# Hand-synchronised rewrite of the batched x·yᵀ kernel: per-engine streams, explicit semaphores, and a hardware loop on the tensor engine

A Trainium2 kernel in Tile, reviewed for correctness before it was run.

## The reference

~~~python
import numpy as np
def setup_inputs():
    batch, n_heads, seq_t, seq_s, channels = 8, 12, 512, 512, 64
    return {
        "x": np.random.randn(batch, n_heads, seq_t, channels).astype(np.float32),
        "y": np.random.randn(batch, n_heads, seq_s, channels).astype(np.float32),
    }
def reference(x: np.ndarray, y: np.ndarray) -> np.ndarray:
    return np.einsum('bhtc,bhsc->bhts', x, y).astype(np.float32)
import numpy as _np_drawn
_drawn = setup_inputs
def setup_inputs():
    _np_drawn.random.seed(105514959)
    return _drawn()
~~~

## The kernel before

This version passed the check below.

~~~python
from contextlib import ExitStack
import concourse.bass as bass
import concourse.tile as tile
from concourse import bass_utils, mybir
from concourse._compat import with_exitstack
from concourse.masks import make_identity
@with_exitstack
def kernel_body(
    ctx: ExitStack,
    tc: tile.TileContext,
    x: bass.AP,
    y: bass.AP,
    out: bass.AP,
):
    nc = tc.nc
    B, H, T, C = x.shape
    _, _, S, _ = y.shape
    P = 128
    G = 4
    Q = P // G
    R = T // Q
    NG = B * H // G
    K = R // 2
    fp32 = mybir.dt.float32
    bf16 = mybir.dt.bfloat16
    assert C * 2 == P and S == T and R == 16
    xv = x.rearrange("b h t c -> (b h t c)").rearrange("(g p n) -> g p n", p=P, n=R * C)
    yv = y.rearrange("b h t c -> (b h t c)").rearrange("(g p n) -> g p n", p=P, n=R * C)
    ov = out.rearrange("b h t s -> (b h t s)").rearrange("(g p n) -> g p n", p=P, n=R * S)
    const = ctx.enter_context(tc.tile_pool(name="const", bufs=1))
    lpool = ctx.enter_context(tc.tile_pool(name="lpool", bufs=6))
    bpool = ctx.enter_context(tc.tile_pool(name="bpool", bufs=2))
    tpool = ctx.enter_context(tc.tile_pool(name="tpool", bufs=2))
    opool = ctx.enter_context(tc.tile_pool(name="opool", bufs=4))
    ptpool = ctx.enter_context(tc.tile_pool(name="ptpsum", bufs=2, space=bass.MemoryType.PSUM))
    pmpool = ctx.enter_context(tc.tile_pool(name="pmpsum", bufs=3, space=bass.MemoryType.PSUM))
    loaded = {}
    def load(g):
        xs = lpool.tile([P, R * C], fp32)
        ys = lpool.tile([P, R * C], fp32)
        nc.sync.dma_start(ys, yv[g])
        nc.sync.dma_start(xs, xv[g])
        loaded[g] = (xs, ys)
    for g in range(6):
        load(g)
    ident = const.tile([P, P], bf16)
    make_identity(nc, ident)
    def prepare(g, made):
        xs, ys = loaded.pop(g)
        yb = bpool.tile([P, R, 2, C], bf16)
        nc.gpsimd.tensor_copy(
            yb, ys.rearrange("p (r c) -> p r c", c=C).unsqueeze(2).to_broadcast([P, R, 2, C])
        )
        xb = bpool.tile([P, R * C], bf16)
        nc.gpsimd.tensor_copy(xb, xs)
        if g + 6 < NG:
            load(g + 6)
        yield
        yT = tpool.tile([P, G * Q, R], bf16)
        xT = tpool.tile([P, K, P], bf16)
        for half in range(2):
            pt = ptpool.tile([P, K, P], bf16)
            for k in range(K):
                nc.tensor.transpose(
                    pt[:, k, :], yb[:, half * K + k].rearrange("p a c -> p (a c)"), ident
                )
            dst = yT[:, :, half * K:(half + 1) * K].rearrange("p n k -> p k n")
            if half == 0:
                nc.vector.tensor_copy(dst, pt)
            else:
                nc.scalar.activation(dst, pt, mybir.ActivationFunctionType.Copy)
            yield
        pt = ptpool.tile([P, K, P], bf16)
        for k in range(K):
            nc.tensor.transpose(pt[:, k, :], xb[:, k * P:(k + 1) * P], ident)
        nc.vector.tensor_copy(xT, pt)
        made[g] = (xT, yT.rearrange("p n k -> p (n k)"))
        yield
    made = {}
    for _ in prepare(0, made):
        pass
    for g in range(NG):
        xT, yT = made.pop(g)
        steps = prepare(g + 1, made) if g + 1 < NG else iter(())
        ot = opool.tile([P, R, S], fp32)
        edge = g == 0 or g == NG - 1
        for k in range(K):
            if k % 2 == 0:
                next(steps, None)
            pm = pmpool.tile([P, 2, S], fp32)
            for h in range(G):
                for par in range(2):
                    nc.tensor.matmul(
                        pm[h * Q:(h + 1) * Q, par, :],
                        xT[par * C:(par + 1) * C, k, h * Q:(h + 1) * Q],
                        yT[par * C:(par + 1) * C, h * S:(h + 1) * S],
                        start=True, stop=True,
                    )
            if k % 2 == 0:
                nc.scalar.activation(ot[:, 2 * k:2 * k + 2, :], pm, mybir.ActivationFunctionType.Copy)
            else:
                nc.vector.tensor_copy(ot[:, 2 * k:2 * k + 2, :], pm)
            if edge and k % 2 == 1:
                a, b = (2 * k - 2) * S, (2 * k + 2) * S
                nc.sync.dma_start(ov[g][:, a:b], ot.rearrange("p r s -> p (r s)")[:, a:b])
        if not edge:
            nc.sync.dma_start(ov[g], ot.rearrange("p r s -> p (r s)"))
_INS = ['x', 'y']
_OUTS = [((8, 12, 512, 512), 'float32')]
def kernel(**inputs):
    import numpy as _np
    import concourse.bacc as _bacc
    import concourse.tile as _tile
    from concourse import mybir as _mybir
    from concourse.bass_utils import run_bass_kernel_spmd as _run
    nc = _bacc.Bacc("TRN2", target_bir_lowering=False, num_devices=1)
    arrays, args = {}, []
    for name in _INS:
        a = _np.ascontiguousarray(inputs[name])
        if a.dtype.kind in "iu":
            a = a.astype(_np.int64)
        arrays[f"in_{name}_dram"] = a
        args.append(nc.dram_tensor(f"in_{name}_dram", a.shape, _mybir.dt.from_np(a.dtype), kind="ExternalInput").ap())
    for i, (shape, dtype) in enumerate(_OUTS):
        dt = _mybir.dt.from_np(_np.dtype(dtype))
        args.append(nc.dram_tensor(f"out_{i}_dram", shape, dt, kind="ExternalOutput").ap())
    with _tile.TileContext(nc) as tc:
        kernel_body(tc, *args)
    r = _run(nc, [arrays], core_ids=[0])
    got = tuple(r.results[0][f"out_{i}_dram"] for i in range(len(_OUTS)))
    return got[0]
~~~

## The change

The rewrite replaces automatic scheduling with one critical section in which each engine has its own instruction stream and every dependency is an explicit semaphore. Buffers become fixed rings: six load slots, two transpose slots, four output slots, two transpose PSUM banks and three two-bank product buffers. The tensor engine's stream becomes a loop of four trips over a body of six groups. It uses semaphores that it consumes by decrementing, while the other engines stay unrolled and count upward. The arithmetic and layouts are meant to match the earlier version.

~~~diff
--- before.py
+++ after.py
@@ -2,9 +2,8 @@
 import concourse.bass as bass
 import concourse.tile as tile
 from concourse import bass_utils, mybir
 from concourse._compat import with_exitstack
-from concourse.masks import make_identity
 @with_exitstack
 def kernel_body(
     ctx: ExitStack,
     tc: tile.TileContext,
@@ -20,92 +19,182 @@
     Q = P // G
     R = T // Q
     NG = B * H // G
     K = R // 2
+    BODY = 6
+    NL = 6
+    NO = 4
+    NT = 2
     fp32 = mybir.dt.float32
     bf16 = mybir.dt.bfloat16
-    assert C * 2 == P and S == T and R == 16
+    COPY = mybir.ActivationFunctionType.Copy
+    assert C * 2 == P and S == T and R == 16 and NG % BODY == 0
     xv = x.rearrange("b h t c -> (b h t c)").rearrange("(g p n) -> g p n", p=P, n=R * C)
     yv = y.rearrange("b h t c -> (b h t c)").rearrange("(g p n) -> g p n", p=P, n=R * C)
     ov = out.rearrange("b h t s -> (b h t s)").rearrange("(g p n) -> g p n", p=P, n=R * S)
-    const = ctx.enter_context(tc.tile_pool(name="const", bufs=1))
-    lpool = ctx.enter_context(tc.tile_pool(name="lpool", bufs=6))
-    bpool = ctx.enter_context(tc.tile_pool(name="bpool", bufs=2))
-    tpool = ctx.enter_context(tc.tile_pool(name="tpool", bufs=2))
-    opool = ctx.enter_context(tc.tile_pool(name="opool", bufs=4))
-    ptpool = ctx.enter_context(tc.tile_pool(name="ptpsum", bufs=2, space=bass.MemoryType.PSUM))
-    pmpool = ctx.enter_context(tc.tile_pool(name="pmpsum", bufs=3, space=bass.MemoryType.PSUM))
-    loaded = {}
-    def load(g):
-        xs = lpool.tile([P, R * C], fp32)
-        ys = lpool.tile([P, R * C], fp32)
-        nc.sync.dma_start(ys, yv[g])
-        nc.sync.dma_start(xs, xv[g])
-        loaded[g] = (xs, ys)
-    for g in range(6):
-        load(g)
-    ident = const.tile([P, P], bf16)
-    make_identity(nc, ident)
-    def prepare(g, made):
-        xs, ys = loaded.pop(g)
-        yb = bpool.tile([P, R, 2, C], bf16)
-        nc.gpsimd.tensor_copy(
-            yb, ys.rearrange("p (r c) -> p r c", c=C).unsqueeze(2).to_broadcast([P, R, 2, C])
-        )
-        xb = bpool.tile([P, R * C], bf16)
-        nc.gpsimd.tensor_copy(xb, xs)
-        if g + 6 < NG:
-            load(g + 6)
-        yield
-        yT = tpool.tile([P, G * Q, R], bf16)
-        xT = tpool.tile([P, K, P], bf16)
-        for half in range(2):
-            pt = ptpool.tile([P, K, P], bf16)
+    sb = ctx.enter_context(tc.tile_pool(name="sb", bufs=1))
+    ps = ctx.enter_context(tc.tile_pool(name="ps", bufs=1, space=bass.MemoryType.PSUM))
+    ident = sb.tile([P, P], bf16)
+    xs = sb.tile([P, NL, R * C], fp32)
+    ys = sb.tile([P, NL, R * C], fp32)
+    xb = sb.tile([P, NT, R * C], bf16)
+    yb = sb.tile([P, NT, R, 2, C], bf16)
+    xT = sb.tile([P, NT, K, P], bf16)
+    yT = sb.tile([P, NT, G * Q, R], bf16)
+    ot = sb.tile([P, NO, R, S], fp32)
+    pt = ps.tile([P, 2, K, P], bf16)
+    pm = ps.tile([P, 3, 2, S], fp32)
+    sem = {}
+    def S_(name):
+        if name not in sem:
+            sem[name] = tc.alloc_semaphore(name)
+        return sem[name]
+    def store_cuts(g):
+        n = 4 if g in (0, NG - 1) else 1
+        return [(i * R // n, (i + 1) * R // n) for i in range(n)]
+    landed = [0] * NG
+    for g in range(NG):
+        landed[g] = 16 * sum(len(store_cuts(i)) for i in range(g % NO, g + 1, NO))
+    with tc.tile_critical():
+        for name in ("ident", "yb0", "yb1", "xb0", "xb1", "T", "y0", "y1", "x", "ma", "mv", "oa", "ov"):
+            S_(name)
+        for i in range(NL):
+            S_(f"ldx{i}"), S_(f"ldy{i}")
+        for i in range(NO):
+            S_(f"st{i}")
+        for i in range(2):
+            S_(f"pt{i}")
+        for i in range(3):
+            S_(f"pm{i}")
+        def load(g):
+            i = g % NL
+            if g >= NL:
+                nc.sync.wait_ge(S_("y1"), g - NL + 1)
+                nc.sync.wait_ge(S_("x"), g - NL + 1)
+            nc.sync.dma_start(ys[:, i], yv[g]).then_inc(S_(f"ldy{i}"), 16)
+            nc.sync.dma_start(xs[:, i], xv[g]).then_inc(S_(f"ldx{i}"), 16)
+        for g in range(NL):
+            load(g)
+        done = 0
+        for g in range(NG):
+            o = ot[:, g % NO].rearrange("p r s -> p (r s)")
+            for a, b in store_cuts(g):
+                done += 1
+                nc.sync.wait_ge(S_("oa"), done)
+                nc.sync.wait_ge(S_("ov"), done)
+                nc.sync.dma_start(ov[g][:, a * S:b * S], o[:, a * S:b * S]).then_inc(S_(f"st{g % NO}"), 16)
+            if g + NL < NG:
+                load(g + NL)
+        for g in range(NG - NO, NG):
+            nc.sync.wait_ge(S_(f"st{g % NO}"), landed[g])
+        nc.gpsimd.memset(ident, 0.0).then_inc(S_("ident"), 1)
+        nc.gpsimd.wait_ge(S_("ident"), 1)
+        nc.gpsimd.affine_select(
+            out=ident, in_=ident, compare_op=mybir.AluOpType.not_equal, fill=1.0, base=0,
+            pattern=[[-1, P]], channel_multiplier=1,
+        ).then_inc(S_("ident"), 1)
+        for g in range(NG):
+            i, t = g % NL, g % NT
+            nc.gpsimd.wait_ge(S_(f"ldy{i}"), 16 * (g // NL + 1))
+            if g >= NT:
+                nc.gpsimd.wait_ge(S_("y1"), g - NT + 1)
+            nc.gpsimd.tensor_copy(
+                yb[:, t], ys[:, i].rearrange("p (r c) -> p r c", c=C).unsqueeze(2).to_broadcast([P, R, 2, C])
+            ).then_inc(S_(f"yb{t}"), 1)
+            nc.gpsimd.wait_ge(S_(f"ldx{i}"), 16 * (g // NL + 1))
+            if g >= NT:
+                nc.gpsimd.wait_ge(S_("x"), g - NT + 1)
+            nc.gpsimd.tensor_copy(xb[:, t], xs[:, i]).then_inc(S_(f"xb{t}"), 1)
+        nc.gpsimd.wait_ge(S_("y1"), NG - NT + 1)
+        nc.gpsimd.sem_inc(S_(f"yb{NG % NT}"), 1)
+        nc.gpsimd.wait_ge(S_("x"), NG - NT + 1)
+        nc.gpsimd.sem_inc(S_(f"xb{NG % NT}"), 1)
+        pe = nc.tensor
+        def take(name, n=1):
+            pe.wait_ge(S_(name), n)
+            pe.sem_inc(S_(name), -n)
+        def transposes(src, bank, signal):
+            take(f"pt{bank}")
             for k in range(K):
-                nc.tensor.transpose(
-                    pt[:, k, :], yb[:, half * K + k].rearrange("p a c -> p (a c)"), ident
+                ins = pe.transpose(pt[:, bank, k], src(k), ident)
+            ins.then_inc(S_(signal), 1)
+        def prepare(i):
+            t = i % NT
+            take(f"yb{t}")
+            for half in range(2):
+                transposes(
+                    lambda k: yb[:, t, half * K + k].rearrange("p a c -> p (a c)"),
+                    (3 * i + half) % 2, f"y{half}",
                 )
-            dst = yT[:, :, half * K:(half + 1) * K].rearrange("p n k -> p k n")
-            if half == 0:
-                nc.vector.tensor_copy(dst, pt)
+                yield
+            take(f"xb{t}")
+            transposes(lambda k: xb[:, t, k * P:(k + 1) * P], (3 * i + 2) % 2, "x")
+            yield
+        pe.wait_ge(S_("ident"), 2)
+        for i in range(2):
+            pe.sem_inc(S_(f"pt{i}"), 1)
+        for i in range(3):
+            pe.sem_inc(S_(f"pm{i}"), 1)
+        for _ in prepare(0):
+            pass
+        with pe.Fori(0, NG // BODY):
+            for i in range(BODY):
+                t = i % NT
+                steps = prepare(i + 1)
+                take("T", 3)
+                for k in range(K):
+                    if k in (1, 3, 5):
+                        next(steps)
+                    m = (i * K + k) % 3
+                    take(f"pm{m}")
+                    for h in range(G):
+                        for par in range(2):
+                            ins = pe.matmul(
+                                pm[h * Q:(h + 1) * Q, m, par, :],
+                                xT[par * C:(par + 1) * C, t, k, h * Q:(h + 1) * Q],
+                                yT[par * C:(par + 1) * C, t, h * Q:(h + 1) * Q].rearrange("c n k -> c (n k)"),
+                                start=True, stop=True,
+                            )
+                    ins.then_inc(S_("ma" if k % 2 == 0 else "mv"), 1)
+        def copy(eng, dst, src):
+            if eng is nc.scalar:
+                return eng.activation(dst, src, COPY)
+            return eng.tensor_copy(dst, src)
+        def evacuate(eng, g, j):
+            t, bank = g % NT, (3 * g + j) % 2
+            eng.wait_ge(S_(("y0", "y1", "x")[j]), g + 1)
+            if j < 2:
+                dst, src = yT[:, t, :, j * K:(j + 1) * K], pt[:, bank].rearrange("p k n -> p n k")
             else:
-                nc.scalar.activation(dst, pt, mybir.ActivationFunctionType.Copy)
-            yield
-        pt = ptpool.tile([P, K, P], bf16)
-        for k in range(K):
-            nc.tensor.transpose(pt[:, k, :], xb[:, k * P:(k + 1) * P], ident)
-        nc.vector.tensor_copy(xT, pt)
-        made[g] = (xT, yT.rearrange("p n k -> p (n k)"))
-        yield
-    made = {}
-    for _ in prepare(0, made):
-        pass
-    for g in range(NG):
-        xT, yT = made.pop(g)
-        steps = prepare(g + 1, made) if g + 1 < NG else iter(())
-        ot = opool.tile([P, R, S], fp32)
-        edge = g == 0 or g == NG - 1
-        for k in range(K):
-            if k % 2 == 0:
-                next(steps, None)
-            pm = pmpool.tile([P, 2, S], fp32)
-            for h in range(G):
-                for par in range(2):
-                    nc.tensor.matmul(
-                        pm[h * Q:(h + 1) * Q, par, :],
-                        xT[par * C:(par + 1) * C, k, h * Q:(h + 1) * Q],
-                        yT[par * C:(par + 1) * C, h * S:(h + 1) * S],
-                        start=True, stop=True,
-                    )
-            if k % 2 == 0:
-                nc.scalar.activation(ot[:, 2 * k:2 * k + 2, :], pm, mybir.ActivationFunctionType.Copy)
-            else:
-                nc.vector.tensor_copy(ot[:, 2 * k:2 * k + 2, :], pm)
-            if edge and k % 2 == 1:
-                a, b = (2 * k - 2) * S, (2 * k + 2) * S
-                nc.sync.dma_start(ov[g][:, a:b], ot.rearrange("p r s -> p (r s)")[:, a:b])
-        if not edge:
-            nc.sync.dma_start(ov[g], ot.rearrange("p r s -> p (r s)"))
+                dst, src = xT[:, t], pt[:, bank]
+            copy(eng, dst, src).then_inc(S_(f"pt{bank}"), 1)
+        for eng, mine, first, ready, stored in (
+            (nc.vector, (0, 2), 1, "mv", "ov"),
+            (nc.scalar, (1,), 0, "ma", "oa"),
+        ):
+            def prep(g, js):
+                if g < NG:
+                    for j in js:
+                        evacuate(eng, g, j)
+                        eng.drain().then_inc(S_("T"), 1)
+                elif 0 in js:
+                    eng.wait_ge(S_("y0"), g + 1)
+                    eng.sem_inc(S_(f"pt{3 * g % 2}"), 1)
+            prep(0, mine)
+            for g in range(NG):
+                o = g % NO
+                if g >= NO:
+                    eng.wait_ge(S_(f"st{o}"), landed[g - NO])
+                after = {2 * (j + (first == 0)): j for j in mine}
+                cuts = [b for _, b in store_cuts(g)]
+                for k in range(first, K, 2):
+                    m = (g * K + k) % 3
+                    eng.wait_ge(S_(ready), g * (K // 2) + k // 2 + 1)
+                    copy(eng, ot[:, o, 2 * k:2 * k + 2], pm[:, m]).then_inc(S_(f"pm{m}"), 1)
+                    if 2 * k + 2 in cuts or 2 * k + 4 in cuts:
+                        eng.drain().then_inc(S_(stored), 1)
+                    if k // 2 < 3 and k // 2 in mine:
+                        prep(g + 1, (k // 2,))
 _INS = ['x', 'y']
 _OUTS = [((8, 12, 512, 512), 'float32')]
 def kernel(**inputs):
     import numpy as _np
~~~

## The check

The check is the build for the chip, then a run in the instruction-level simulator with its race detector on. The run must end, and the outputs must be finite and agree with the reference within bounds. The ways it can end:

A. it passes
B. a data race: two accesses to the same memory (SBUF, PSUM or DRAM) that nothing orders, a PSUM bank conflict among them
C. a semaphore race: a wait that different increments can meet, or an increment or clear that is not ordered with a wait and can change what the wait sees
D. deadlock or hang: instructions wait on each other for ever, whether the build finds the cycle, the simulator stops, or the run times out
E. NaN or inf turns up in an output or on the way
F. wrong values: finite, but they differ from the reference by more than the check allows
G. a read of memory that was never written or still holds another tile's data, or an access out of bounds
H. the build refuses the kernel: no space, an operand or instruction that the hardware rules do not allow, or a check of the builder such as low-precision accumulation
I. the chip stops the program with an error

## The review, before the run

Constants: NG=24, K=8, BODY=6, so the PE loop makes 4 trips.

**Ring indices across the loop edge.** PE uses `m = (i * K + k) % 3`, bank `(3 * i + half) % 2` and `t = i % NT`; the consumers use absolute `g`. One trip advances 48 products, 18 transpose batches and 6 groups. These are multiples of 3, 2 and 2, so the indices agree on every trip.

**Consumed semaphores (`take`).** In the argument used here, each needs its next increment to come after the decrement.
- `yb{t}`/`xb{t}`: Pool's copy for g waits `y1`/`x` ≥ g-1, which PE signals after taking group g-2.
- `pt{bank}`: batch n+2 takes the credit from evacuating batch n. The next credit needs batch n+2's signal, so at most one is outstanding.
- `pm{m}`: the same argument holds through `ma`/`mv`.
- `T`: `take("T", 3)` needs two Vector drains and one Scalar drain. Those for g+1 wait on transposes that PE issues at k=1, 3, 5 of group g, after that take. The three increments are always the right three.

**Monotonic counts.**
- `ma` and `mv` gain 4 per group, matching `g * (K // 2) + k // 2 + 1`.
- For `oa`/`ov`, an edge group drains at Vector k=1,3,5,7 (2k+2 = 4,8,12,16) and Scalar k=0,2,4,6 (2k+4 = 4,8,12,16). Other groups drain once each, at k=7 and k=6. SP's `done` reaches 30 on both.
- `landed` always waits for the full total: 64 for group 0, 80 for group 4, 144 for group 23. Four stores sharing one semaphore therefore cannot satisfy it partially.
- Each `ldx`/`ldy` semaphore has one DMA in flight.

**Phantom group 24.** The last body calls `prepare(24)`. Pool supplies `yb0` and `xb0` after `y1`, `x` ≥ 23. Batches 72, 73, 74 use banks 0, 1, 0. Credits for 72 and 73 come from evacuating 70 and 71. For 74, Vector does `eng.sem_inc(S_(f"pt{3 * g % 2}"), 1)` at g=24, which is pt0, after `y0` ≥ 25. It reads group 22's data, which is written and idle. No hang and no uninitialised read.

**Buffer reuse.**
- `yT`/`xT` slot t is overwritten only after group g's transposes, which PE issues after all matmuls of g-2. The Trainium skill's TensorE page says matmuls complete in program order.
- `ys`/`xs` slots reload after `y1`/`x` ≥ g-5, which implies that Pool's copies finished.
- `ot` waits on `st{o}`. `T`, `oa` and `ov` sit on `drain()`, which the skill's PSUM page accepts as a completion signal.

**Deadlock.** Vector's product k=1 precedes its wait for `y0`, and PE issues that transpose before matmul k=1. `x` at k=5 needs the bank that Vector frees after k=1. Scalar waits for `y1` after k=2; PE issues it at k=3, needing only earlier evacuations. SP's load g+6 waits on group g, already done when store g is issued. No cycle found.

**Space and banks.** SBUF is 200.25 KiB, the same as before. PSUM is 4 KiB + 12 KiB = 8 banks, and each `pm[:, m]` is two whole banks. The `par` halves go to different banks, so row tiles do not share one.

**Values.** The `"p k n -> p n k"` view moves the permutation from destination to source. `yT[..., h*Q:(h+1)*Q]` flattened is the same 512 columns as before. The hand-built identity fills 1.0 where p-j=0, with a wait between memset and select. Dtypes are unchanged.

**Least trusted.** `pe.sem_inc(S_(name), -n)` needs the builder to accept a negative amount and the detector to follow decrements. Next is trace order: SP's stores name `ot`, and PE's matmuls name `xT`/`yT`, before the code that writes them. The critical section must accept that. Vector and Scalar also write interleaved 16-byte runs of one `yT` slot unordered; these are disjoint bytes, safe under exact tracking.

Chances: A 0.67, B 0.07, C 0.06, D 0.06, E 0.01, F 0.02, G 0.03, H 0.07, I 0.01.

Forecast: A

## The result

The version passed the check. It also gave the right result on a Trainium2 chip.

## An earlier try

An earlier version of this change failed with a semaphore race:

~~~text
SemaphoreRace: Pool (I-396) increments semaphore 101:yb from 1 to 2 and is not ordered after PE (I-804)'s wait for it >= 1, which can be met by Pool (I-386) (incremented it to 1) and also by this update: on hardware the wait may pass after either.
~~~

From that version to this one:

~~~diff
--- before.py
+++ after.py
@@ -55,7 +55,7 @@
     for g in range(NG):
         landed[g] = 16 * sum(len(store_cuts(i)) for i in range(g % NO, g + 1, NO))
     with tc.tile_critical():
-        for name in ("ident", "yb", "xb", "T", "y0", "y1", "x", "ma", "mv", "oa", "ov"):
+        for name in ("ident", "yb0", "yb1", "xb0", "xb1", "T", "y0", "y1", "x", "ma", "mv", "oa", "ov"):
             S_(name)
         for i in range(NL):
             S_(f"ldx{i}"), S_(f"ldy{i}")
@@ -99,13 +99,15 @@
                 nc.gpsimd.wait_ge(S_("y1"), g - NT + 1)
             nc.gpsimd.tensor_copy(
                 yb[:, t], ys[:, i].rearrange("p (r c) -> p r c", c=C).unsqueeze(2).to_broadcast([P, R, 2, C])
-            ).then_inc(S_("yb"), 1)
+            ).then_inc(S_(f"yb{t}"), 1)
             nc.gpsimd.wait_ge(S_(f"ldx{i}"), 16 * (g // NL + 1))
             if g >= NT:
                 nc.gpsimd.wait_ge(S_("x"), g - NT + 1)
-            nc.gpsimd.tensor_copy(xb[:, t], xs[:, i]).then_inc(S_("xb"), 1)
-        nc.gpsimd.sem_inc(S_("yb"), 1)
-        nc.gpsimd.sem_inc(S_("xb"), 1)
+            nc.gpsimd.tensor_copy(xb[:, t], xs[:, i]).then_inc(S_(f"xb{t}"), 1)
+        nc.gpsimd.wait_ge(S_("y1"), NG - NT + 1)
+        nc.gpsimd.sem_inc(S_(f"yb{NG % NT}"), 1)
+        nc.gpsimd.wait_ge(S_("x"), NG - NT + 1)
+        nc.gpsimd.sem_inc(S_(f"xb{NG % NT}"), 1)
         pe = nc.tensor
         def take(name, n=1):
             pe.wait_ge(S_(name), n)
@@ -117,14 +119,14 @@
             ins.then_inc(S_(signal), 1)
         def prepare(i):
             t = i % NT
-            take("yb")
+            take(f"yb{t}")
             for half in range(2):
                 transposes(
                     lambda k: yb[:, t, half * K + k].rearrange("p a c -> p (a c)"),
                     (3 * i + half) % 2, f"y{half}",
                 )
                 yield
-            take("xb")
+            take(f"xb{t}")
             transposes(lambda k: xb[:, t, k * P:(k + 1) * P], (3 * i + 2) % 2, "x")
             yield
         pe.wait_ge(S_("ident"), 2)
@@ -174,6 +176,9 @@
                     for j in js:
                         evacuate(eng, g, j)
                         eng.drain().then_inc(S_("T"), 1)
+                elif 0 in js:
+                    eng.wait_ge(S_("y0"), g + 1)
+                    eng.sem_inc(S_(f"pt{3 * g % 2}"), 1)
             prep(0, mine)
             for g in range(NG):
                 o = g % NO
~~~

## Which parts matter

Each of these was run through the same check:

- the change without its part at lines 6 to 6 (from `from concourse.masks import make_identity`) of the kernel before: passed the check

## Why

The rewrite holds because PE takes each consumed semaphore before the next increment can arrive, and because every total matches. The run passed with the race detector on. The orderings below are read from the code.

**`yb` and `xb`.** An earlier try decides this one. With a single `yb`, the tool reported: "Pool (I-396) increments semaphore 101:yb from 1 to 2 and is not ordered after PE (I-804)'s wait for it >= 1". By a count of Pool's instructions, I-386 is the copy of group 22 and I-396 the last `sem_inc` on `yb`, for the extra group; nothing ordered that `sem_inc` after PE's take for group 22, nor after the completion of the copy of group 22, so either increment could meet the wait of 1.

Now each transpose slot has its own semaphore. From group 2 on, Pool's copy of group g first waits `nc.gpsimd.wait_ge(S_("y1"), g - NT + 1)`, so `y1` is at least g-1. PE signals that after group g-2's `take(f"yb{t}")` on the same slot. `xb{t}` is ordered through `x` in the same way.

**The extra group 24.** `prepare(i + 1)` in the last body prepares a group that does not exist, so credits must be supplied for it.
- Pool raises `yb0` after `y1` reaches 23, which follows PE's take for group 22. Group 23's own copies wait only for 22. Without the added waits, the last increments would not be ordered after PE's takes for group 22.
- Bank 0 of `pt` serves even batches. Batches 0 to 74 make 38 takes. The initial credit and the evacuations of batches 0 to 70 make 37. The missing one is `eng.sem_inc(S_(f"pt{3 * g % 2}"), 1)` at g=24, after `y0` reaches 25 and so after batch 72's take.
- The earlier try lacked this credit. By the count, PE's take for batch 74, at k=5 of the last group of the last body, comes after every bank-0 evacuation in the program. It would have waited for ever. That version stopped at the race, so this is not run.
- Bank 1 balances at 37 takes and 37 credits.

**`T`.** `take("T", 3)` precedes k=1, 3, 5, where PE issues the next group's transposes. The next group's three drains wait for those transposes, so none can arrive before the take. Vector and Scalar also reach those drains only after copying products of the current group, which PE computes after the take. By that order, moving the first `next(steps)` above the take would not by itself break this (not run).

**`pm`.** Product n+3 takes the credit from evacuating product n. The next credit follows the signal of n+3. Scalar and Vector alternate as the source, but PE's take lies between them.

**Loop indices.** One body makes 48 products, 18 batches and 6 groups. These are multiples of 3, 2 and 2, so body-local `m`, bank and `t` agree with the unrolled engines. `BODY = 3` would make body-local `t` disagree with the other engines on every second trip (not run).

**Stores.** `landed` waits for the full total on each `st{o}` (64 after group 0). `oa` and `ov` each reach 30.

The run with the `make_identity` import kept also passed. Nothing else in the new code uses that import, so it says nothing about the synchronisation. No run isolates the semaphore split, the added Pool waits or the extra `pt` credit, so the need for each rests on the tool message or on counting. Nothing shown gives speed.

## On a chip

A run on a Trainium2 chip gave the right result, so basic function there is settled, but no number of repeats or other timings is shown. The wait-then-decrement with `pe.sem_inc(S_(name), -n)` rests on nothing shown beyond these runs. For the stores, the code waits for full totals, as the Trainium skill's page "DMA: Bandwidth & Descriptors" requires, because a partial semaphore value does not tell which bytes have landed.

## The review in hindsight

The forecast was right. The deciding step was the condition, sufficient here, that each consumed semaphore "needs its next increment to come after the decrement", applied to each name. For `yb{t}`/`xb{t}` it gave the exact chain: Pool waits for `y1`/`x` ≥ g-1, which PE signals after taking group g-2. The earlier try had the same Pool waits before its copies, but none before the last `sem_inc`, which nothing ordered after the take of group 22.

The review also followed the extra group to the end. It found that batch 74 needs a `pt0` credit that no evacuation supplies, and named the `eng.sem_inc` line that gives it.

Its least trusted place, the negative `sem_inc`, turned out harmless: the build and the detector accepted it. The interleaved `yT` writes by Vector and Scalar, also marked as doubtful, passed as disjoint bytes.

One point was left brief. The review says that Pool supplies `yb0` and `xb0` after `y1`, `x` ≥ 23, but not why 22 would be too early. Group 22's take is the last on those names before the extra group's own, and a count of 22 covers only groups 0 to 21.

## What to carry to other kernels

When a consumer waits for a semaphore and then decrements it, check that the producer's next increment either is ordered after that wait or cannot meet the wait in place of the increment it is meant for. If a producer can run n slots ahead of a consumer that decrements, a safe way is to use one semaphore per slot and make the producer wait on a signal that the consumer's last read of that slot raises on completion, after the take. When a hardware loop prepares one item too many, count takes against credits for every semaphore in that last round, and order each made-up credit like a real one.
